# A change to a kernel

A Trainium2 kernel in Tile. Each change is traced through the code before it is run; then its result is given, and at the end why.

## The inputs

From the reference program:

~~~python
D_MODEL = 2048
BATCH = 1
SEQ = 1024
DEPTH = 1
CTX_LEN = 256
GRID_W = 64
N_DIR = 2
D_MIX = D_MODEL
SSD_WIDTH = D_MIX // 2
GDN_WIDTH = D_MIX - SSD_WIDTH
SSD_HEAD_DIM = 64
SSD_HEADS = SSD_WIDTH // SSD_HEAD_DIM
SSD_GROUPS = 2
SSD_HEADS_PER_GROUP = SSD_HEADS // SSD_GROUPS
SSD_STATE = 128
SSD_CONV_DIM = SSD_WIDTH + 2 * SSD_GROUPS * SSD_STATE
GDN_HEAD_DIM = 128
GDN_HEADS = GDN_WIDTH // GDN_HEAD_DIM
GDN_CONV_DIM = 3 * GDN_WIDTH
CONV_K = 5
CHUNK = 128
EPS = 1e-6
OFF_XBC = D_MIX
OFF_DT = OFF_XBC + SSD_CONV_DIM
OFF_QKV = OFF_DT + N_DIR * SSD_HEADS
OFF_BETA = OFF_QKV + GDN_CONV_DIM
OFF_ALPHA = OFF_BETA + N_DIR * GDN_HEADS
IN_DIM = OFF_ALPHA + N_DIR * GDN_HEADS
kernel_name = 'hybrid_ssd_gdn_prefix_dit'
_drawn_inputs = setup_inputs
def setup_inputs(seed: int = 0) -> dict:
    key = jax.random.key(seed)
    ks = jax.random.split(key, 20)
    f32 = jnp.float32
    def nrm(k, shape, s):
        return jax.random.normal(k, shape, f32) * s
    return {
        'x': nrm(ks[0], (BATCH, SEQ, D_MODEL), 1.0),
        'c': nrm(ks[1], (BATCH, D_MODEL), 1.0),
        'ctx': nrm(ks[2], (BATCH, CTX_LEN, D_MODEL), 1.0),
        'c_ctx': nrm(ks[3], (D_MODEL,), 1.0),
        'w_ada': nrm(ks[4], (DEPTH, D_MODEL, 3 * D_MODEL), 0.5 * D_MODEL ** -0.5),
        'b_ada': nrm(ks[5], (DEPTH, 3 * D_MODEL), 0.01),
        'pre_norm_w': 1.0 + nrm(ks[6], (DEPTH, D_MODEL), 0.05),
        'post_norm_w': 1.0 + nrm(ks[7], (DEPTH, D_MODEL), 0.05),
        'w_in': nrm(ks[8], (DEPTH, D_MODEL, IN_DIM), D_MODEL ** -0.5),
        'conv_ssd_w': nrm(ks[9], (DEPTH, CONV_K, SSD_CONV_DIM), CONV_K ** -0.5),
        'conv_ssd_b': nrm(ks[10], (DEPTH, SSD_CONV_DIM), 0.02),
        'conv_gdn_w': nrm(ks[11], (DEPTH, CONV_K, GDN_CONV_DIM), CONV_K ** -0.5),
        'ssd_a_log': jnp.log(jax.random.uniform(ks[12], (DEPTH, N_DIR, SSD_HEADS), f32, 1.0, 16.0)),
        'ssd_dt_bias': _dt_bias_init(ks[13], (DEPTH, N_DIR, SSD_HEADS)),
        'ssd_d': 1.0 + nrm(ks[14], (DEPTH, SSD_HEADS), 0.1),
        'ssd_norm_w': 1.0 + nrm(ks[15], (DEPTH, SSD_WIDTH), 0.05),
        'gdn_a_log': jnp.log(jax.random.uniform(ks[16], (DEPTH, N_DIR, GDN_HEADS), f32, 1.0, 16.0)),
        'gdn_dt_bias': _dt_bias_init(ks[17], (DEPTH, N_DIR, GDN_HEADS)),
        'gdn_norm_w': 1.0 + nrm(ks[18], (DEPTH, GDN_HEAD_DIM), 0.05),
        'w_out': nrm(ks[19], (DEPTH, D_MIX, D_MODEL), D_MIX ** -0.5),
    }
def setup_inputs(seed=0):
    import zlib
    import numpy as np
    out = dict(_drawn_inputs(seed))
    spreads = {}
    factors = {'ctx': 5.364,
     'c_ctx': 7.95,
     'b_ada': 4.902,
     'post_norm_w': 3.73,
     'conv_ssd_b': 7.994,
     'ssd_d': 4.766,
     'ssd_norm_w': 4.248,
     'gdn_norm_w': 7.333}
    for name, (base, spread) in spreads.items():
        noise = np.random.default_rng([zlib.crc32(name.encode()), seed]).standard_normal(out[name].shape)
        drawn = base * np.exp(spread * noise) if base else spread * noise
        out[name] = jnp.asarray(drawn.astype(out[name].dtype))
    for name, factor in factors.items():
        out[name] = (out[name] * factor).astype(out[name].dtype)
    return out
~~~

## The kernel

This version passes the check below. Parts that the changes do not touch are left out, as marked.

~~~python
from contextlib import ExitStack
import concourse.bass as bass
import concourse.tile as tile
from concourse import mybir
from concourse._compat import with_exitstack
F32 = mybir.dt.float32
F32R = mybir.dt.float32r
F16 = mybir.dt.float16
I32 = mybir.dt.int32
AF = mybir.ActivationFunctionType
ALU = mybir.AluOpType
P = 128
DM = 2048
KB = DM // P
KH = KB // 2
NL = 1024
NC = 256
T = NL + NC
NCH = T // P
NLC = NL // P
ROW = 64
EPS = 1e-6
NWO = 8
WB = 6
CHAIN, BACK, FORTH = 2500, 3200, 5500
# ... lines 26 to 30 left out
WO = DM // NWO
# ... lines 32 to 38 left out
class Layer:
    def __init__(self, ctx, tc, a, out):
        self.ctx, self.tc, self.nc, self.a, self.out = ctx, tc, tc.nc, a, out
        self.pool = lambda name, bufs=1, **kw: ctx.enter_context(tc.tile_pool(name=name, bufs=bufs, **kw))
# ... lines 43 to 51 left out
    def phase(self, **tags):
        if self.phase_pool is not None:
            self.phase_pool.close()
        self.phase_pool = ExitStack()
        self.phase_tags = tags
        self.psm = self.phase_pool.enter_context(self.tc.tile_pool(name="psm", bufs=1, space=bass.MemoryType.PSUM,
                                                                   reuse_waits="tile"))
    def ps(self, tag="m"):
        return self.psm.tile([P, 512], F32, tag=tag, name="ps_" + tag, bufs=self.phase_tags[tag])
    def psd(self):
        self.nd += 1
        if "e" in self.phase_tags and self.e_ok and self.nd % 3 == 0:
            return self.ps("e")
        return self.psum.tile([P, 512], F32, tag="d", name="ps_d", bufs=2)
# ... lines 66 to 72 left out
    def c(self, shape, name):
        return self.const.tile(shape, F32, tag=name, name=name)
    def m(self, shape, name):
        return self.mix_pool.tile(shape, F32, tag=name, name=name)
    def transpose(self, out, in_):
        n = in_.shape[0]
        self.clock += 110
        self.nc.tensor.transpose(out=out, in_=in_, identity=self.ident[:n, :n])
    def mm(self, out, lhsT, rhs, **kw):
        n = rhs.shape[-1] if len(rhs.shape) == 2 else rhs.shape[-1] * rhs.shape[-2]
        self.clock += 2 + n * (4 if rhs.dtype == F32 else 1) / 2.4
        self.nc.tensor.matmul(out=out, lhsT=lhsT, rhs=rhs, **kw)
    def mix(self, dense, lanes):
        self.lanes = [[lane, 0.0] for lane in lanes]
        self.dense_until = None
        alive = True
        while alive or self.lanes:
            moved = False
            for it in list(self.lanes):
                if it[1]() if callable(it[1]) else it[1] <= self.clock:
                    moved = True
                    try:
                        r = next(it[0])
                        it[1] = r if callable(r) else self.clock + r
                    except StopIteration:
                        self.lanes.remove(it)
            if alive and (self.dense_until is None or self.dense_until()):
                moved = True
                try:
                    self.dense_until = next(dense)
                except StopIteration:
                    alive = False
                if self.dense_until is not None:
                    self.blocked_at = self.clock
            if not moved:
                later = [it[1] for it in self.lanes if not callable(it[1])]
# ... lines 109 to 114 stand in the diff
        self.ones = self.c([P, P], "ones")
        self.mneg = self.m([P, 2, P], "mneg")
        nc.gpsimd.memset(self.ones, 1.0)
        self.causal(self.st)
        nc.gpsimd.memset(self.ident, 0.0)
        nc.gpsimd.affine_select(out=self.ident, in_=self.ident, compare_op=ALU.not_equal, fill=1.0,
# ... lines 121 to 128 left out
    def causal(self, pool):
        self.mask = self.mneg if pool is None else pool.tile([P, 2, P], F32, tag="mask", name="mask", bufs=1)
        for d, s in ((0, 1), (1, -1)):
            self.nc.gpsimd.affine_select(out=self.mask[:, d], in_=self.ones, compare_op=ALU.is_ge, fill=0.0,
                                         base=0, pattern=[[s, P]], channel_multiplier=-s)
    def pow_(self, out, in_, e):
        n = in_.shape[-1]
        self.nc.gpsimd.tensor_tensor(out=out, in0=in_, in1=e.to_broadcast([P, n]), op=ALU.pow)
    def scale_of(self, pool, ssq):
        nc = self.nc
        n = ssq.shape[-1]
# ... lines 140 to 147 left out
        h = pool.tile([P, 1], I32, tag="hexp", name="hexp", bufs=4)
        nc.vector.tensor_scalar(out=h, in0=s.bitcast(I32), scalar1=1, scalar2=EXP_BITS,
                                op0=ALU.logical_shift_right, op1=ALU.bitwise_and)
        t = pool.tile([P, 1], I32, tag="scl", name="scl", bufs=4)
        nc.vector.tensor_scalar(out=t, in0=h, scalar1=-1, scalar2=TOP_EXP << 23, op0=ALU.mult, op1=ALU.add)
        return t.bitcast(F32), h
    def kept_scale(self, pool, ssq, name):
        nc = self.nc
        t, n = self.c([P, 1], name), self.const.tile([P, 1], I32, tag="n" + name, name="n" + name)
        nc.vector.tensor_copy(out=t, in_=self.scale_of(pool, ssq)[0])
        nc.vector.tensor_scalar(out=n, in0=t.bitcast(I32), scalar1=-1, scalar2=(381 - TOP_EXP) << 23,
                                op0=ALU.mult, op1=ALU.add)
        return t, n
    def inverse_of(self, pool, h, n):
        t = pool.tile([P, 1], I32, tag="inv", name="inv", bufs=4)
        self.nc.vector.tensor_tensor(out=t, in0=h, in1=n, op=ALU.add)
        return t.bitcast(F32)
    def params(self):
# ... lines 166 to 188 left out
        pt = self.ps()
# ... lines 190 to 209 left out
        self.ssd_d = kept[:, 9:17]
# ... lines 211 to 216 left out
    def ada_pool(self, st):
        return st.enter_context(self.tc.tile_pool(name="ada", bufs=2, side="right", reuse_waits="tile"))
    def start(self):
        nc, a = self.nc, self.a
        self.ld = self.ctx_start.enter_context(self.tc.tile_pool(name="ld", bufs=1, side="right"))
        xs = ExitStack()
# ... lines 223 to 276 left out
        nc.scalar.copy(out=self.u16[0][k], in_=t)
# ... lines 278 to 280 left out
    def x_tiles(self, ld, ts):
        nc, a = self.nc, self.a
        for t in ts:
# ... lines 284 to 295 left out
            for g in range(4):
                pt = self.ps()
# ... lines 298 to 302 left out
    def ada_load(self, ld, col, n):
        ws = []
# ... lines 305 to 312 left out
        ps = self.ps()
# ... lines 314 to 322 left out
    def gate_rows(self):
        st = ExitStack()
# ... lines 325 to 328 left out
        ws = self.ada_load(ld, 2 * DM, 256)
        yield 12000
        for g in range(8):
            now, ws = ws, self.ada_load(ld, 2 * DM + (g + 1) * 256, 256) if g < 7 else None
# ... lines 333 to 335 left out
            self.mm(out=pg[0:1, 0:256], lhsT=self.sel[:, 0:1], rhs=row, start=True, stop=True)
# ... lines 337 to 340 left out
        r = [ld.tile([KB, P], F32, tag=f"gr{i}", name=f"gr{i}", bufs=1) for i in range(3)]
# ... lines 342 to 348 left out
    def ada_block(self, ld, j2):
        nc = self.nc
        pt = self.pss()
        for i in range(2):
            row = self.ada_cols(ld, self.ada_load(ld, (i * KB + 2 * j2) * P, 2 * P), 2 * P)
            for q in range(2):
                o = (2 * q + i) * 2
                nc.tensor.matmul(out=pt[:, o:o + 2], lhsT=row[:, q * P:(q + 1) * P], rhs=self.sel, start=True, stop=True)
        pc = ld.tile([P, 4, 2], F32, tag="pc", name="pc")
        nc.vector.tensor_copy(out=pc.rearrange("p a b -> p (a b)"), in_=pt[:, 0:8])
        for q in range(2):
            j = 2 * j2 + q
            sh, sc = self.sh[:, j], self.sc[:, j]
            nc.vector.tensor_scalar(out=sh, in0=pc[:, 2 * q], scalar1=self.b_ada[:, j:j + 1], scalar2=None, op0=ALU.add)
            nc.vector.tensor_scalar(out=sc, in0=pc[:, 2 * q + 1], scalar1=self.b_ada[:, KB + j:KB + j + 1], scalar2=None,
# ... lines 364 to 366 left out
            for s, lo, n in ((0, 0, NL), (1, NL, NC)):
# ... lines 368 to 370 left out
    def w_raw(self, col, n=P, spare=False):
        out = []
        for h in range(2):
# ... lines 374 to 379 left out
            out.append(w)
# ... lines 381 to 383 left out
        self.nc.sync.dma_start(out=w[:, :, o:o + n], in_=src.rearrange("(k p) n -> p k n", p=P))
    def w16_tile(self):
        return self.w_tile().rearrange("p k n -> p (k n)").bitcast(F16).rearrange("p (i k n) -> p i k n", i=2, n=P)
# ... lines 387 to 398 stand in the diff
        ssq = self.wp.tile([P, 2], F32, tag="wsq", name="wsq", bufs=4)
        for h in range(2):
            nc.scalar.activation(out=w16[h][:, 0], in_=w[h], func=AF.Square, accum_out=ssq[:, h:h + 1])
        yield 11000
        t, e = self.scale_of(self.wp, ssq)
        self.clock += 200
        for h in range(2):
            nc.scalar.activation(out=w16[h][:, 0], in_=w[h], func=AF.Copy, scale=t)
            for s in (slice(0, KH // 2), slice(KH // 2, KH)):
                nc.vector.scalar_tensor_tensor(out=w16[h][:, 1, s], in0=w[h][:, s], scalar=t, in1=w16[h][:, 0, s],
                                               op0=ALU.mult, op1=ALU.subtract)
        return w16, e
    def w_pairs(self, i):
        w16, t = yield from self.split_lane(self.w_raw(self.plan[i]))
        self.ahead = i, w16, self.inverse_of(self.wp, t, self.nus)
    def w_pair(self, i):
        yield lambda: self.ahead is not None
        at, w16, inv = self.ahead
        assert at == i
        self.ahead = None
        if i + 1 < len(self.plan):
            self.lanes.append([self.w_pairs(i + 1), self.clock])
        return w16, inv
    def products(self, ps, w16, k, lo, n):
        for i, (a, b) in enumerate(((0, 0), (0, 1), (1, 0))):
            self.nc.tensor.matmul(out=ps, lhsT=w16[k // KH][:, a, k % KH], rhs=self.u16[b][k][:, lo:lo + n],
                                  start=(k == 0 and i == 0), stop=(k == KB - 1 and i == 2))
    def group(self, w16, lo, n):
        ps = self.psd()[:, 0:n]
        for k in range(KB):
            for i, (a, b) in enumerate(((0, 0), (0, 1), (1, 0))):
                self.mm(out=ps, lhsT=w16[k // KH][:, a, k % KH], rhs=self.u16[b][k][:, lo:lo + n],
# ... lines 431 to 433 left out
    def z_evac(self, m, h, ps, inv):
# ... lines 435 to 437 left out
        if inv is not None:
            f = self.wp.tile([P, 1], F32, tag="hinv", name="hinv", bufs=4)
            nc.gpsimd.tensor_scalar(out=f, in0=inv, scalar1=0.5, scalar2=None, op0=ALU.mult)
        nc.scalar.activation(out=t, in_=ps, func=AF.Tanh, scale=f)
        nc.vector.scalar_tensor_tensor(out=t, in0=t, scalar=1.0, in1=ps, op0=ALU.add, op1=ALU.mult)
        nc.scalar.activation(out=t, in_=t, func=AF.Copy, scale=f)
# ... lines 444 to 447 left out
    def z_blocks(self, wt):
        ms = list(wt)
        pz = {(m, h): self.psd() if len(ms) == 1 else self.ps() for i, m in enumerate(ms) for h in range(2)}
# ... lines 451 to 457 left out
    def z_block(self, i, m):
        w, inv = yield from self.w_pair(i)
        for h in range(2):
            ps = yield from self.group(w, h * 512, 512)
            self.z_evac(m, h, ps, inv)
    def conv_block(self, i, taps, bias, ctx_too, pool=None):
        nc = self.nc
        w, inv = yield from self.w_pair(i)
# ... lines 466 to 495 left out
    def gates(self):
        nc, a = self.nc, self.a
        st = ExitStack()
        ld = st.enter_context(self.tc.tile_pool(name="gt", bufs=1, side="right", reuse_waits="tile"))
        t_ = lambda shape, name: ld.tile(shape, F32, tag=name, name=name)
# ... lines 501 to 506 left out
        bias, neg = t_([P, 48], "bias"), t_([P, 48], "neg")
# ... lines 508 to 513 left out
        for g, n in ((0, 8), (8, 2)):
            pt = self.ps()
# ... lines 516 to 524 left out
        be = t_([P, NCH, 16], "be")
# ... lines 526 to 549 left out
        self.gr = self.dram.tile([48, T], F32, tag="gr", name="gr")
        self.er = self.dram.tile([32, T], F32, tag="er", name="er")
        for d in range(2):
            rows = t_([48, T], f"rows{d}")
            for g, n in ((0, 4), (4, 4), (8, 2)):
                pt = self.ps()
# ... lines 556 to 565 left out
        pf, pb, pt = self.ps(), self.ps(), self.ps()
# ... lines 567 to 571 left out
        G = self.G = self.m([P, 48, NCH], "G")
# ... lines 573 to 582 left out
        self.dtw = self.m([P, 32, NCH], "dtw")
# ... lines 584 to 599 left out
    def gdn_post(self, h, qT, kT, vT):
        nc, sp = self.nc, self.gp
        t_ = lambda shape, name, **kw: sp.tile(shape, F32, tag=name, name=name, **kw)
# ... lines 603 to 606 left out
        for src, dst, o, g, n in ((kT, ktok, 0, 0, 4), (kT, ktok, 0, 4, 4), (kT, ktok, 0, 8, 2), (vT, vr, None, 0, 4),
                                  (vT, vr, None, 4, 4), (vT, vr, None, 8, 2), (qT, None, NCH, 0, 4), (qT, None, NCH, 4, 4)):
            yield 1800
            pt = self.ps()
# ... lines 611 to 616 left out
            if o is not None:
                for i in range(n):
                    sq = sp.tile([P, P], F16, tag="sq", name="sq", bufs=2)
# ... lines 620 to 648 left out
    def gdn_prep(self, h, D):
        nc, sp = self.nc, self.gp
        t_ = lambda shape, name, **kw: sp.tile(shape, F32, tag=name, name=name, **kw)
# ... lines 652 to 674 left out
    def invert_blocks(self, A):
        nc, sp = self.nc, self.gp
        t_ = lambda shape, name, **kw: sp.tile(shape, F32, tag=name, name=name, **kw)
        Q = 2 * NCH
# ... lines 679 to 701 left out
    def invert(self, A, xc):
        nc, sp = self.nc, self.gp
        t_ = lambda shape, name, **kw: sp.tile(shape, F32, tag=name, name=name, **kw)
        Q = 2 * NCH
# ... lines 706 to 722 left out
        B = lambda b: slice(32 * b, 32 * b + 32)
        pairs = [(0, 0, 1), (0, 2, 3), (1, 1, 0), (1, 3, 2)]
        D = (xt[:, f], xc[:, g])
# ... lines 726 to 730 left out
        nc.scalar.copy(out=vt, in_=v3(pv))
# ... lines 732 to 743 left out
        H = lambda b: slice(64 * b, 64 * b + 64)
# ... lines 745 to 763 left out
    def chain_start(self, h, D):
        nc, sp = self.nc, self.gp
        t_ = lambda shape, name, **kw: sp.tile(shape, F32, tag=name, name=name, **kw)
        D["o"] = t_([P, NLC, P], "o")
        D["ss"], D["s2"], D["si"] = t_([P, NLC], "ss"), t_([P, NLC], "s2"), t_([P, NLC], "si")
        D["passed"] = [0] * NLC
        iq = D["inv"][:, NCH:NCH + NLC]
# ... lines 771 to 773 left out
    def finish_pair(self, D, a, b):
        nc, sp, o, ss, s2, si = self.nc, self.gp, D["o"], D["ss"], D["s2"], D["si"]
        for c in (a, b):
            jk = sp.tile([P, P], F16, tag="jk", name="jk", bufs=2)
            nc.scalar.activation(out=jk, in_=o[:, c], func=AF.Square, accum_out=ss[:, c:c + 1])
        s = slice(a, b + 1, b - a)
# ... lines 780 to 783 left out
        nc.gpsimd.tensor_tensor(out=o[:, s], in0=o[:, s], in1=ss[:, s].unsqueeze(2).to_broadcast([P, 2, P]), op=ALU.mult)
    def gdn_chain(self, h, D, d):
        nc, sp = self.nc, self.gp
        t_ = lambda shape, name, **kw: sp.tile(shape, F32, tag=name, name=name, **kw)
        o, passed = D["o"], D["passed"]
        S = None
        order = ([8, 9] + list(range(8)), [9, 8] + list(range(7, -1, -1)))[d]
        def ahead(c):
            kc = D["kT"][:, c * P:(c + 1) * P]
            vq = t_([P, 4, P], f"vq{d}", bufs=2)
            if c >= NLC:
# ... lines 795 to 798 left out
        nxt = ahead(order[0])
        yield 3000
        for step in range(NCH):
            c = order[step]
            col = 32 + d * 8 + h
            lat = c < NLC
            kc, vq, at = nxt
# ... lines 806 to 808 left out
            else:
                self.mm(out=ps[:, 0:P], lhsT=kc, rhs=S, start=True, stop=True)
                if lat:
                    self.mm(out=ps[:, P:2 * P], lhsT=vq[:, 2], rhs=S, start=True, stop=True)
# ... lines 813 to 815 left out
                if lat:
# ... lines 817 to 820 left out
                    else:
                        nc.scalar.activation(out=o[:, c], in_=ps[:, P:2 * P], func=AF.Copy,
                                             scale=self.eG[:, col - 32, c:c + 1])
                yield CHAIN
            px = ps[:, 2 * P:3 * P]
            self.mm(out=px, lhsT=D["T"][:, d, c], rhs=r, start=True, stop=True)
            x = t_([P, P], f"r{d}")
            xw = t_([P, P], f"xw{d}", bufs=1)
            last = step == NCH - 1
            if not last:
                nc.vector.tensor_scalar(out=xw, in0=px, scalar1=D["pw"][:, d, c:c + 1], scalar2=None, op0=ALU.mult)
            if lat:
                nc.scalar.activation(out=x, in_=px, func=AF.Copy, scale=D["nb"][:, d, c:c + 1])
            yield CHAIN
# ... lines 835 to 840 stand in the diff
                else:
                    nc.vector.scalar_tensor_tensor(out=Sn, in0=S, scalar=self.cd[:, col, c:c + 1],
                                                   in1=pS, op0=ALU.mult, op1=ALU.add)
# ... lines 844 to 851 stand in the diff
                if passed[c] == 4 and passed[m] == 4:
                    self.finish_pair(D, min(c, m), max(c, m))
            yield CHAIN
    def gdn_end(self, h, D):
        nc, sp, o = self.nc, self.gp, D["o"]
        t_ = lambda shape, name, **kw: sp.tile(shape, F32, tag=name, name=name, **kw)
        y2 = t_([P, 2], "y2")
        for g in range(2):
            s = slice(g * 512, g * 512 + 512)
# ... lines 861 to 863 left out
            pt = self.ps(f"c{g}")
            for i in range(4):
                c = 4 * g + i
                self.transpose(pt[:, i * P:(i + 1) * P], o[:, c])
            nc.vector.scalar_tensor_tensor(out=z, in0=pt, scalar=self.gdn_nw, in1=z, op0=ALU.mult, op1=ALU.mult)
            nc.sync.dma_start(out=self.yd[8 + h][:, s], in_=z)
# ... lines 870 to 890 stand in the diff
            px = self.ps("x")
            for b in range(2):
# ... lines 893 to 906 stand in the diff
                nc.gpsimd.tensor_tensor(out=Hn, in0=H, in1=bc(self.cd[:, hs[d], c], PD), op=ALU.mult)
# ... lines 908 to 914 stand in the diff
            return y
        def before(c, H, y):
            po = self.ps("z")[:, 0:R * PD]
            for b in range(2):
                self.mm(out=po[:, b * P:(b + 1) * P], lhsT=H[:, 2 * b:2 * b + 2].rearrange("p r q -> p (r q)"),
                        rhs=CT[:, c * P:(c + 1) * P], start=True, stop=True)
            nc.vector.tensor_tensor(out=y, in0=po.rearrange("p (b t) -> p b t", t=P), in1=y, op=ALU.mult)
# ... lines 922 to 987 stand in the diff
        s = slice(hf * 512, hf * 512 + 512)
        if xT is None:
            yg = t_([P, 4, 512], "xs", bufs=2)
            y = [yg[:, b] for b in range(4)]
# ... lines 992 to 998 stand in the diff
            else:
                z = t_([P, 512], "zg", bufs=2)
                nc.sync.dma_start(out=z, in_=self.zd[4 * g + b][:, s])
            if xT is None:
                nc.sync.dma_start(out=y[b], in_=self.yr[4 * g + b][:, s])
            nc.vector.tensor_tensor(out=y[b], in0=y[b], in1=z, op=ALU.mult)
# ... lines 1005 to 1010 stand in the diff
        rs = t_([P, 4], "rs")
# ... lines 1012 to 1021 stand in the diff
            nc.vector.scalar_tensor_tensor(out=y[b], in0=y[b], scalar=self.ssd_nw[:, k:k + 1], in1=pb,
                                           op0=ALU.mult, op1=ALU.mult)
            if xT is None:
                p = sp.tile([P, 2, 512], F16, tag="p16", name="p16", bufs=1)
# ... lines 1026 to 1028 left out
            nc.scalar.copy(out=hi, in_=y[b])
            nc.vector.tensor_tensor(out=lo, in0=y[b], in1=hi, op=ALU.subtract)
            if xT is None:
                nc.sync.dma_start(out=self.y2[k][:, :, s], in_=p)
    def y16(self, k, i, s):
        j = (k + 8) % 16
        return self.U.bitcast(F16)[:, j, i * NL:(i + 1) * NL][:, s]
    def y_pairs(self):
        nc, sp = self.nc, self.sp
        for k in range(8, 16):
            for hf in range(2):
                s = slice(hf * 512, hf * 512 + 512)
                t = sp.tile([P, 512], F32, tag="zg", name="yl", bufs=2)
                nc.sync.dma_start(out=t, in_=self.yd[k][:, s])
                p = sp.tile([P, 2, 512], F16, tag="p16", name="p16", bufs=1)
                nc.scalar.activation(out=p[:, 0], in_=t, func=AF.Copy, scale=self.ys)
# ... lines 1045 to 1047 left out
    def y_load(self):
        for k in list(range(8, 16)) + list(range(4)):
            j = (k + 8) % 16
            self.nc.sync.dma_start(out=self.U.bitcast(F16)[:, j, 0:2 * NL].rearrange("p (i t) -> p i t", i=2),
                                   in_=self.y2[k])
    def wo_load(self, g):
        nc = self.nc
        ssq = self.wp.tile([P, 10], F32, tag="wosq", name="wosq", bufs=2)
# ... lines 1056 to 1062 stand in the diff
            ws = [None] * 4
        raw, n = {}, 0
        for i, q in enumerate((0, 1, 2, 3)):
            if ws[i] is None:
                d = 1 if g == 1 else 4
                raw[q] = [(k, k + d, self.U[:, 4 * q + k:4 * q + k + d, NL:NL + WO]) for k in range(0, 4, d)]
            else:
                raw[q] = [(0, 4, ws[i])]
            for lo, hi, r in raw[q]:
                nc.sync.dma_start(out=r, in_=self.a["w_out"][0, (4 * q + lo) * P:(4 * q + hi) * P, g * WO:(g + 1) * WO]
                                  .rearrange("(k p) n -> p k n", p=P))
                jk = (self.sp.tile([P, 512], F32, tag="zg", name="jkw", bufs=2) if g < 2 else
                      self.tmp.tile([P, 512], F32, tag="t", name="jkw")).bitcast(F16)[:, 0:(hi - lo) * WO]
                nc.scalar.activation(out=jk.rearrange("p (k n) -> p k n", n=WO), in_=r, func=AF.Square,
# ... lines 1077 to 1082 left out
    def wo_split(self, g, raw, sc, w16, qs=(2, 3, 0, 1)):
        nc = self.nc
        for q in qs:
            w = self.fp.tile([P, KH, P], F32, tag="wx", name="wx", bufs=4) if g % 2 else self.w_tile()
            w = w16[q] = w.rearrange("p k n -> p (k n)").bitcast(F16).rearrange("p (i k n) -> p i k n", i=2, n=WO)
            for lo, hi, r in raw[q]:
                nc.scalar.activation(out=w[:, 0, lo:hi], in_=r, func=AF.Copy, scale=sc)
                nc.vector.scalar_tensor_tensor(out=w[:, 1, lo:hi], in0=r, scalar=sc, in1=w[:, 0, lo:hi],
                                               op0=ALU.mult, op1=ALU.subtract)
    def wo_products(self, ps, w16, t):
        s = slice(t * P, (t + 1) * P)
        for i in range(KB):
            k = (i + 8) % 16
            for j, (p, q) in enumerate(((0, 0), (0, 1), (1, 0))):
                self.nc.tensor.matmul(out=ps, lhsT=self.y16(k, p, s), rhs=w16[k // 4][:, q, k % 4],
                                      start=(i == 0 and j == 0), stop=(i == KB - 1 and j == 2))
    def finish(self, first):
        nc, a, tc = self.nc, self.a, self.tc
        st = ExitStack()
        fp = self.fp = st.enter_context(tc.tile_pool(name="fin", bufs=1, side="right", reuse_waits="tile"))
        t_ = lambda shape, name, **kw: fp.tile(shape, F32, tag=name, name=name, **kw)
        w16, inv, banks, second = first
        for g in range(NWO):
# ... lines 1106 to 1111 left out
            if g == 0:
                ss = t_([P, NLC, 8], "sso")
                raw = [t_([P, DM], f"raw{t}") for t in range(NLC)]
                gp = t_([P, DM], "gp")
                nc.sync.dma_start(out=gp, in_=self.gpr.rearrange("k p -> (k p)").partition_broadcast(P))
            for t in range(NLC):
                ps = banks.get(t) if g == 0 else None
                if ps is None:
                    ps = self.psd()[:, 0:WO]
                    self.wo_products(ps, w16, t)
                jk = t_([P, WO], "jko", bufs=2)
                nc.scalar.activation(out=jk, in_=ps, func=AF.Square, scale=inv, accum_out=ss[:, t, g:g + 1])
                s = slice(g * WO, (g + 1) * WO)
                nc.vector.scalar_tensor_tensor(out=raw[t][:, s], in0=ps, scalar=inv, in1=gp[:, s],
                                               op0=ALU.mult, op1=ALU.mult)
                if g == NWO - 1:
# ... lines 1128 to 1131 left out
                    n = 512 if t == NLC - 1 else NL
                    for lo in range(0, DM, n):
                        if lo % NL == 0:
                            x = self.w_tile().rearrange("p k n -> p (k n)")
                            nc.sync.dma_start(out=x, in_=a["x"][0, t * P:(t + 1) * P, lo:lo + NL])
                        o = raw[t][:, lo:lo + n]
                        nc.vector.scalar_tensor_tensor(out=o, in0=o, scalar=r, in1=x[:, lo % NL:lo % NL + n],
# ... lines 1139 to 1146 left out
        st.close()
    def y_scale(self):
        nc = self.nc
        sq = self.c([P, 2], "sqy")
# ... lines 1151 to 1156 stand in the diff
        self.zd = [self.dram.tile([P, NL], F32, tag=f"zd{m}", name=f"zd{m}") for m in range(16)]
        self.yd = [self.dram.tile([P, NL], F32, tag=f"yd{m}", name=f"yd{m}") for m in range(16)]
        self.y2 = [self.dram.tile([P, 2, NL], F16, tag=f"y2{m}", name=f"y2{m}") for m in range(16)]
        self.yr = [self.dram.tile([P, NL], F32, tag=f"yr{m}", name=f"yr{m}") for m in range(8)]
        main = ExitStack()
        pool = lambda name, bufs: main.enter_context(tc.tile_pool(name=name, bufs=bufs))
        self.utp = self.pool("ut", 1)
        self.wp = self.pool("wp", 2)
        self.tmp = self.pool("tmp", 2)
        self.mix_pool = pool("mix", 1)
# ... lines 1167 to 1178 left out
        self.ctx_start = ExitStack()
        self.st = self.ctx_start.enter_context(tc.tile_pool(name="st", bufs=2, side="right"))
        self.phase(m=5)
        self.constants()
        wt = self.start()
        self.cv = pool("cv", 5)
# ... lines 1185 to 1191 stand in the diff
            i = 0
            for k, m in steps:
                if k == "W":
                    yield lambda: self.sp is not None
                    continue
                if k == "z":
                    yield from self.z_block(i, m)
                else:
                    blocks[k, m] = yield from (self.gdn_block if k == "g" else self.ssd_block)(i, m)
                done.add((k, m))
                i += 1
        def until(*what):
            return lambda: all(w in done for w in what)
        def heads_lane():
            yield 8000
            yield from self.gate_rows()
            yield 3000
            self.ctx_start.close()
            self.phase(m=2, c0=1, c1=1, e=1)
            self.gp = gp.enter_context(tc.tile_pool(name="gp", bufs=1, side="right", reuse_waits="tile"))
            for h in range(8):
                yield until(("g", 8 + h))
                yield until(("g", 16 + h))
                yield until(("g", h), *([("C", h - 2, 0), ("C", h - 2, 1)] if h > 1 else []))
                yield 3500
                ks = [blocks["g", m] for m in (h, 8 + h, 16 + h)]
                heads[h] = yield from self.gdn_post(h, *ks)
# ... lines 1219 to 1225 stand in the diff
        def chain_lane(d):
            for h in range(8):
                yield until(("I", h), *([("E", h - 1)] if h else []))
                if ("o", h) not in done:
                    self.chain_start(h, heads[h])
                    done.add(("o", h))
                yield from self.gdn_chain(h, heads[h], d)
                done.add(("C", h, d))
                if d == 0:
                    yield until(("C", h, 1))
                    self.live -= 1
                    if h == 7:
                        self.e_ok = False
# ... lines 1239 to 1270 stand in the diff
        wo16 = {}
        self.wo_split(0, raw, sc, wo16)
        self.z_blocks({7: (w16, inv7)})
        self.y_load()
        w16 = wo16
        second = self.wo_load(1)
# ... lines 1277 to 1284 stand in the diff
        self.finish((w16, inv, banks, second))
        self.phase_pool.close()
@with_exitstack
def hybrid_layer_kernel(ctx, tc, a, out):
    Layer(ctx, tc, a, out).build()
_INS = ['x', 'c', 'ctx', 'c_ctx', 'w_ada', 'b_ada', 'pre_norm_w', 'post_norm_w', 'w_in', 'conv_ssd_w', 'conv_ssd_b',
        'conv_gdn_w', 'ssd_a_log', 'ssd_dt_bias', 'ssd_d', 'ssd_norm_w', 'gdn_a_log', 'gdn_dt_bias', 'gdn_norm_w',
        'w_out']
def kernel(**inputs):
# ... lines 1294 to 1296 left out
    from concourse.bass_utils import run_bass_kernel_spmd as _run
    nc = _bacc.Bacc("TRN2", target_bir_lowering=False, num_devices=1)
    arrays, args = {}, {}
    for name in _INS:
        v = _np.ascontiguousarray(inputs[name])
        arrays[f"in_{name}_dram"] = v
        args[name] = nc.dram_tensor(f"in_{name}_dram", v.shape, mybir.dt.from_np(v.dtype), kind="ExternalInput").ap()
    out = nc.dram_tensor("out_0_dram", (1, NL, DM), F32, kind="ExternalOutput").ap()
# ... lines 1305 to 1308 left out
~~~

## The check

Each version is built for the chip and then run in the instruction-level simulator with its race detector on. The run must end, and the outputs must be finite and agree with the reference within bounds. A version can fail by a data race, a semaphore race, a deadlock, NaN or inf, wrong values, a read of memory that it has not written, or a refusal by the build. The simulator fills memory that was never written with NaN and refuses most reads of bytes that still belong to an earlier tile. Tile gives a tile its slot at its first write; tiles of one tag take their slots in the order in which the code first writes them, while other ready work may be reordered; a deadlock over slots is found when the kernel is built.

## Change 1, to the kernel above

~~~diff
--- before.py
+++ after.py
@@ -109,6 +109,12 @@
                 assert later, "the lanes wait for each other"
                 self.idle += min(later) - self.clock
                 self.clock = min(later)
+    def at_once(self, lane):
+        while True:
+            try:
+                next(lane)
+            except StopIteration as e:
+                return e.value
     def constants(self):
         nc = self.nc
         self.ident = self.c([P, P], "ident")
@@ -387,12 +393,7 @@
     def w_tile(self):
         return self.wp.tile([P, KH, P], F32, tag="w", name="w", bufs=WB)
     def split(self, w, n=P):
-        it = self.split_lane(w, n)
-        while True:
-            try:
-                next(it)
-            except StopIteration as e:
-                return e.value
+        return self.at_once(self.split_lane(w, n))
     def split_lane(self, w, n=P):
         nc = self.nc
         w16 = [self.w16_tile()[:, :, :, 0:n] for _ in range(2)]
@@ -835,6 +836,10 @@
             if not last:
                 pS = ps[:, 3 * P:4 * P]
                 self.mm(out=pS, lhsT=vq[:, 1], rhs=xw, start=True, stop=True)
+            if lat:
+                po = ps[:, 2 * P:3 * P]
+                self.mm(out=po, lhsT=at, rhs=x, start=True, stop=True)
+            if not last:
                 Sn = t_([P, P], f"S{d}", bufs=2)
                 if step == 0:
                     nc.vector.tensor_scalar(out=Sn, in0=pS, scalar1=-1.0, scalar2=None, op0=ALU.mult)
@@ -844,8 +849,6 @@
                 S = Sn
                 nxt = ahead(order[step + 1])
             if lat:
-                po = ps[:, 2 * P:3 * P]
-                self.mm(out=po, lhsT=at, rhs=x, start=True, stop=True)
                 nc.vector.tensor_tensor(out=o[:, c], in0=po, in1=o[:, c], op=ALU.add)
                 passed[c] += 1
                 m = NLC - 1 - c
@@ -870,21 +873,22 @@
             nc.scalar.activation(out=o[:, 4 * g:4 * g + 4].rearrange("p c k -> p (c k)"), in_=z, func=AF.Square,
                                  accum_out=y2[:, g:g + 1])
         nc.gpsimd.tensor_tensor(out=self.ysq[:, h:h + 1], in0=y2[:, 0:1], in1=y2[:, 1:2], op=ALU.add)
-    def ssd_quarter(self, Q, xT, BT, CT):
+    def b_tokens(self, BT):
+        t_ = lambda shape, name, **kw: self.sp.tile(shape, F32, tag=name, name=name, **kw)
+        btok = t_([P, NCH, P], "btok", bufs=2)
+        for g, n in ((0, 4), (4, 4), (8, 2)):
+            yield 1500
+            pt = self.ps("y")
+            for i in range(n):
+                self.transpose(pt[:, i * P:(i + 1) * P], BT[:, (g + i) * P:(g + i + 1) * P])
+            self.nc.scalar.copy(out=btok[:, g:g + n].rearrange("p c k -> p (c k)"), in_=pt[:, 0:n * P])
+        return btok
+    def ssd_quarter(self, Q, xT, BT, CT, btok):
         nc, sp = self.nc, self.sp
         t_ = lambda shape, name, **kw: sp.tile(shape, F32, tag=name, name=name, **kw)
         R, PD = 4, 64
         hs = [slice(d * 16 + Q * R, d * 16 + Q * R + R) for d in range(2)]
         bc = lambda ap, n: ap.unsqueeze(2).to_broadcast([P, R, n])
-        if Q % 2 == 0:
-            self.btok = t_([P, NCH, P], "btok")
-            for g, n in ((0, 4), (4, 4), (8, 2)):
-                yield 1500
-                pt = self.ps("y")
-                for i in range(n):
-                    self.transpose(pt[:, i * P:(i + 1) * P], BT[:, (g + i) * P:(g + i + 1) * P])
-                nc.scalar.copy(out=self.btok[:, g:g + n].rearrange("p c k -> p (c k)"), in_=pt[:, 0:n * P])
-        btok = self.btok
         h4 = lambda ap: ap.rearrange("p (r q) -> p r q", q=PD)
         xs = t_([P, NCH, R, PD], "xs", bufs=2)
         def xtok(c):
@@ -893,14 +897,13 @@
                 self.transpose(px[:, b * P:(b + 1) * P], xT[b][:, c * P:(c + 1) * P])
             nc.scalar.copy(out=xs[:, c], in_=h4(px[:, 0:2 * P]))
         def scaled(d, c):
-            xd = t_([P, R, PD], "xd", bufs=3)
-            for r in range(R):
-                nc.scalar.activation(out=xd[:, r], in_=xs[:, c, r], func=AF.Copy, scale=self.dtw[:, hs[d].start + r, c:c + 1])
+            xd = t_([P, R, PD], "xd", bufs=2)
+            nc.gpsimd.tensor_tensor(out=xd, in0=xs[:, c], in1=bc(self.dtw[:, hs[d], c], PD), op=ALU.mult)
             return xd
         def state(d, c, H, xd):
             pst = self.ps("h")[:, 0:R * PD]
             self.mm(out=pst, lhsT=btok[:, c], rhs=xd.rearrange("p r q -> p (r q)"), start=True, stop=True)
-            Hn = t_([P, R, PD], f"H{d}", bufs=2)
+            Hn = t_([P, R, PD], f"H{d}", bufs=2 - d)
             if H is None:
                 nc.scalar.copy(out=Hn, in_=h4(pst))
             else:
@@ -908,7 +911,7 @@
                 nc.vector.tensor_tensor(out=Hn, in0=h4(pst), in1=Hn, op=ALU.add)
             return Hn
         def decays(d, c):
-            y = t_([P, 2, P], f"y{d}", bufs=3)
+            y = t_([P, 2, P], f"y{d}", bufs=2)
             for j in range(2):
                 nc.sync.dma_start(out=y[64 * j:64 * j + 64],
                                   in_=self.er[hs[d], c * P:(c + 1) * P].rearrange("(b j) t -> j b t", j=2)[j].partition_broadcast(64))
@@ -922,66 +925,73 @@
             return y
         def within(c):
             s = slice(c * P, (c + 1) * P)
-            E = t_([P, 2, R, P], "E", bufs=2)
+            E, E1 = t_([P, R, P], "E", bufs=3), t_([P, R, P], "E1")
             for d in range(2):
-                nc.sync.dma_start(out=E[:, d], in_=self.gr[hs[d], s].partition_broadcast(P))
+                nc.sync.dma_start(out=(E, E1)[d], in_=self.gr[hs[d], s].partition_broadcast(P))
             for d in range(2):
-                for r in range(R):
-                    j = d * 16 + Q * R + r
-                    nc.scalar.activation(out=E[:, d, r], in_=E[:, d, r], func=AF.Identity, bias=self.G[:, j, c:c + 1])
-            nc.vector.copy_predicated(out=E[:, 0], mask=self.mask[:, 1].bitcast(I32).unsqueeze(1).to_broadcast([P, R, P]), data=E[:, 1])
-            nc.scalar.activation(out=E[:, 0], in_=E[:, 0], func=AF.Exp)
-            nc.vector.copy_predicated(out=E[:, 0], mask=self.ident.bitcast(I32).unsqueeze(1).to_broadcast([P, R, P]),
+                nc.gpsimd.tensor_tensor(out=(E, E1)[d], in0=(E, E1)[d], in1=bc(self.G[:, hs[d], c], P), op=ALU.add)
+            nc.vector.copy_predicated(out=E, mask=self.mask[:, 1].bitcast(I32).unsqueeze(1).to_broadcast([P, R, P]), data=E1)
+            nc.scalar.activation(out=E, in_=E, func=AF.Exp)
+            nc.vector.copy_predicated(out=E, mask=self.ident.bitcast(I32).unsqueeze(1).to_broadcast([P, R, P]),
                                       data=bc(self.dts[:, Q * R:Q * R + R, c], P))
+            return E
+        def weigh(c, E):
+            s = slice(c * P, (c + 1) * P)
             pc = self.ps("x")[:, 0:P]
             self.mm(out=pc, lhsT=BT[:, s], rhs=CT[:, s], start=True, stop=True)
-            nc.vector.tensor_tensor(out=E[:, 0], in0=E[:, 0], in1=pc.unsqueeze(1).to_broadcast([P, R, P]), op=ALU.mult)
-            return E
-        order = [9, 8, 7, 6, 5, 4, 3, 2, 1, 0]
-        xtok(order[0])
-        H, xd, y = None, scaled(1, order[0]), None
-        yield 3000
-        for i, c in enumerate(order):
-            if i < NCH - 1:
-                xtok(order[i + 1])
-                yn = decays(1, order[i + 1]) if order[i + 1] < NLC else None
-            if c < NLC:
-                before(c, H, y)
-                for b in range(2):
-                    xo = xT[b][:, c * P:(c + 1) * P]
-                    nc.vector.scalar_tensor_tensor(out=xo, in0=xo, scalar=self.ssd_d[:, 2 * Q + b:2 * Q + b + 1],
-                                                   in1=y[:, b], op0=ALU.mult, op1=ALU.add)
-            if i < NCH - 1:
-                H = state(1, c, H, xd)
-                y = yn
-                xd = scaled(1, order[i + 1]) if i < NCH - 2 else None
-            yield BACK
-        order = [8, 9, 0, 1, 2, 3, 4, 5, 6, 7]
-        H, xd, y, E = None, scaled(0, order[0]), None, None
-        yield 1500
-        for i, c in enumerate(order):
-            s = slice(c * P, (c + 1) * P)
-            if i < NCH - 1:
-                En = within(order[i + 1]) if order[i + 1] < NLC else None
-                yn = decays(0, order[i + 1]) if order[i + 1] < NLC else None
-            if c < NLC:
-                before(c, H, y)
-                for b in range(2):
-                    nc.gpsimd.tensor_tensor(out=xT[b][:, s], in0=y[:, b], in1=xT[b][:, s], op=ALU.add)
-                py = self.ps("y")
-                for r in range(R):
-                    o = r % 2 * PD
-                    self.mm(out=py[o:o + PD, r // 2 * P:r // 2 * P + P], lhsT=xs[:, c, r], rhs=E[:, 0, r],
-                            start=True, stop=True)
-                for b in range(2):
-                    nc.vector.tensor_tensor(out=xT[b][:, s], in0=py[:, b * P:(b + 1) * P], in1=xT[b][:, s], op=ALU.add)
-            if i < NCH - 1:
-                H = state(0, c, H, xd)
-                y, E = yn, En
-                xd = scaled(0, order[i + 1]) if i < NCH - 2 else None
-            yield FORTH if c < NLC else BACK
-        for b in range(2 if Q < 2 else 0):
-            nc.sync.dma_start(out=self.yr[2 * Q + b], in_=xT[b][:, 0:NL])
+            nc.vector.tensor_tensor(out=E, in0=E, in1=pc.unsqueeze(1).to_broadcast([P, R, P]), op=ALU.mult)
+        def backward():
+            order = [9, 8, 7, 6, 5, 4, 3, 2, 1, 0]
+            xtok(order[0])
+            H, xd, y = None, scaled(1, order[0]), None
+            yield 3000
+            for i, c in enumerate(order):
+                if i < NCH - 1:
+                    xtok(order[i + 1])
+                    yn = decays(1, order[i + 1]) if order[i + 1] < NLC else None
+                if c < NLC:
+                    before(c, H, y)
+                    for b in range(2):
+                        xo = xT[b][:, c * P:(c + 1) * P]
+                        nc.vector.scalar_tensor_tensor(out=xo, in0=xo, scalar=self.ssd_d[:, 2 * Q + b:2 * Q + b + 1],
+                                                       in1=y[:, b], op0=ALU.mult, op1=ALU.add)
+                if i < NCH - 1:
+                    H = state(1, c, H, xd)
+                    y = yn
+                    xd = scaled(1, order[i + 1]) if i < NCH - 2 else None
+                yield BACK
+        def forward():
+            order = [8, 9, 0, 1, 2, 3, 4, 5, 6, 7, None, None]
+            H, xd, y = None, scaled(0, order[0]), None
+            Es = [None, None]
+            yield 1500
+            for i, c in enumerate(order[:NCH]):
+                n, n2 = order[i + 1:i + 3]
+                lat = lambda c: c is not None and c < NLC
+                Es.append(within(n2) if lat(n2) else None)
+                yn = decays(0, n) if lat(n) else None
+                if lat(c):
+                    s = slice(c * P, (c + 1) * P)
+                    before(c, H, y)
+                    for b in range(2):
+                        nc.gpsimd.tensor_tensor(out=xT[b][:, s], in0=y[:, b], in1=xT[b][:, s], op=ALU.add)
+                    py = self.ps("y")
+                    for r in range(R):
+                        o = r % 2 * PD
+                        self.mm(out=py[o:o + PD, r // 2 * P:r // 2 * P + P], lhsT=xs[:, c, r], rhs=Es[i][:, r],
+                                start=True, stop=True)
+                    for b in range(2):
+                        nc.vector.tensor_tensor(out=xT[b][:, s], in0=py[:, b * P:(b + 1) * P], in1=xT[b][:, s], op=ALU.add)
+                if i < NCH - 1:
+                    H = state(0, c, H, xd)
+                    y = yn
+                    xd = scaled(0, n) if i < NCH - 2 else None
+                if lat(n):
+                    weigh(n, Es[i + 1])
+                yield FORTH if i else BACK
+            for b in range(2 if Q < 2 else 0):
+                nc.sync.dma_start(out=self.yr[2 * Q + b], in_=xT[b][:, 0:NL])
+        return backward(), forward()
     def ssd_norm(self, g, hf, xT):
         nc, sp = self.nc, self.sp
         t_ = lambda shape, name, **kw: sp.tile(shape, F32, tag=name, name=name, **kw)
@@ -992,7 +1002,7 @@
         else:
             y = [x[:, s] for x in xT]
         pn = self.pss()
-        sq = t_([P, 512], "sqs")
+        sq = t_([P, 512], "E1")
         for b in range(4):
             if 4 * g + b == 7:
                 z = self.z7[hf]
@@ -1005,6 +1015,7 @@
             nc.scalar.activation(out=z if b else sq, in_=y[b], func=AF.Square)
             if b:
                 nc.vector.tensor_tensor(out=sq, in0=sq, in1=z, op=ALU.add)
+        yield 8000
         for c in range(4):
             nc.tensor.matmul(out=pn[:, c:c + 1], lhsT=sq[:, c * P:(c + 1) * P], rhs=self.ones[:, 0:1],
                              start=True, stop=True)
@@ -1012,10 +1023,14 @@
         nc.vector.tensor_scalar(out=rs, in0=pn[:, 0:4], scalar1=1.0 / 512, scalar2=EPS, op0=ALU.mult, op1=ALU.add)
         self.pow_(rs, rs, self.mhalf)
         nc.gpsimd.tensor_scalar(out=rs, in0=rs, scalar1=self.ys, scalar2=None, op0=ALU.mult)
+        dgs = []
+        for i in range(4):
+            dg = t_([P, P], "dg", bufs=4)
+            nc.vector.tensor_scalar(out=dg, in0=self.ident, scalar1=rs[:, i:i + 1], scalar2=None, op0=ALU.mult)
+            dgs.append(dg)
+        yield 6000
         pb = self.ps("h")
-        for i in range(4):
-            dg = t_([P, P], "dg", bufs=2)
-            nc.vector.tensor_scalar(out=dg, in0=self.ident, scalar1=rs[:, i:i + 1], scalar2=None, op0=ALU.mult)
+        for i, dg in enumerate(dgs):
             nc.tensor.matmul(out=pb[:, i * P:(i + 1) * P], lhsT=self.ones, rhs=dg, start=True, stop=True)
         for b in range(4):
             k = 4 * g + b
@@ -1056,7 +1071,7 @@
         quarter = lambda w: w.rearrange("p k n -> p (k n)").rearrange("p (k n) -> p k n", n=WO)
         if g == 0:
             yb = self.sp.tile([P, 2, 4, WO], F32, tag="xs", name="wr", bufs=2)
-            ws = [yb[:, 0], yb[:, 1]] + [self.sp.tile([P, 4, WO], F32, tag="E", name="wr", bufs=2) for _ in range(2)]
+            ws = [yb[:, 0], yb[:, 1]] + [self.sp.tile([P, NCH, P], F32, tag="btok", name="wr", bufs=2).rearrange("p c k -> p (c k)")[:, 0:4 * WO].rearrange("p (k n) -> p k n", n=WO) for _ in range(2)]
         elif g == 1:
             ws = [None] * 2 + [quarter(self.w_tile()) for _ in range(2)]
         else:
@@ -1151,6 +1166,7 @@
         jk8 = self.c([P, 8], "jk8")
         nc.scalar.activation(out=jk8, in_=self.ssd_nw, func=AF.Square, scale=(512.0 ** 0.5) * 1.01, accum_out=sq[:, 0:1])
         nc.vector.tensor_reduce(out=sq[:, 1:2], in_=self.ysq[:, 0:8], axis=mybir.AxisListType.X, op=ALU.add)
+        yield 5000
         self.ys, self.nys = self.kept_scale(self.wp, sq, "ys")
     def build(self):
         tc = self.tc
@@ -1185,7 +1201,7 @@
         self.z_blocks(wt)
         self.gates()
         blocks, heads, done = {}, {}, set()
-        gp, sp = ExitStack(), ExitStack()
+        gp, sp, forth = ExitStack(), ExitStack(), {}
         self.live = 0
         self.sp = None
         def dense():
@@ -1219,7 +1235,7 @@
                 self.live -= 1
                 yield from self.gdn_prep(h, heads[h])
                 self.live -= 1
-                yield 34000
+                yield 40000
                 yield from self.invert(heads[h]["T"], heads[h]["xc"])
                 yield 2000
                 done.add(("I", h))
@@ -1239,32 +1255,41 @@
                     yield until(("z", 8 + h)) if h >= 4 else 0
                     yield from self.gdn_end(h, heads[h])
                     done.add(("E", h))
-        def quarters_lane():
+        def back_lane():
             yield until(("E", 7))
             yield until(("s", 1))
             gp.close()
-            self.phase(x=1, y=2, z=1, h=1)
+            self.phase(x=2, y=1, z=1, h=1)
             self.sp = sp.enter_context(tc.tile_pool(name="sp", bufs=1, side="right", reuse_waits="tile"))
             self.causal(None)
-            self.y_scale()
+            yield from self.y_scale()
             for Q in range(4):
-                yield until(*[("s", m) for m in (2 * Q, 2 * Q + 1, 8 + Q // 2, 10 + Q // 2)])
-                if Q == 3:
-                    for m in range(2):
-                        yield 6000
-                        self.ssd_norm(0, m, None)
-                    yield 6000
-                yield 3000
-                yield from self.ssd_quarter(Q, [blocks["s", 2 * Q + b] for b in range(2)], blocks["s", 8 + Q // 2],
-                                            blocks["s", 10 + Q // 2])
+                yield until(*[("s", m) for m in (2 * Q, 2 * Q + 1, 8 + Q // 2, 10 + Q // 2)],
+                            *([("F", Q - 2)] if Q > 1 else []))
+                yield 2500
+                if Q % 2 == 0:
+                    btok = yield from self.b_tokens(blocks["s", 8 + Q // 2])
+                    yield 2000
+                back, forth[Q] = self.ssd_quarter(Q, [blocks["s", 2 * Q + b] for b in range(2)], blocks["s", 8 + Q // 2],
+                                                  blocks["s", 10 + Q // 2], btok)
+                yield from back
+                done.add(("B", Q))
                 if Q == 0:
                     self.y_pairs()
+            yield until(("F", 2))
+            for m in range(2):
+                yield from self.ssd_norm(0, m, None)
+        def forth_lane():
+            for Q in range(4):
+                yield until(("B", Q))
+                yield from forth[Q]
+                done.add(("F", Q))
                 if Q < 2:
                     self.live -= 2 + (Q == 1)
         def first_weights():
             yield from self.w_pairs(0)
         with tc.manual_schedule(engines={mybir.EngineType.PE}):
-            self.mix(dense(), [chain_lane(0), chain_lane(1), heads_lane(), quarters_lane(), first_weights()])
+            self.mix(dense(), [chain_lane(0), chain_lane(1), heads_lane(), forth_lane(), back_lane(), first_weights()])
         at, w16, inv7 = self.ahead
         raw, wsq0 = self.wo_load(0)
         sc, inv = self.wo_scale(wsq0)
@@ -1277,8 +1302,8 @@
         banks = {}
         for t in range(7):
             if t % 4 == 0:
-                self.ssd_norm(1, t // 4, [blocks["s", 4 + b] for b in range(4)])
-            banks[t] = (self.psd() if t in (0, 1) else self.ps("--xyzhy"[t]))[:, 0:WO]
+                self.at_once(self.ssd_norm(1, t // 4, [blocks["s", 4 + b] for b in range(4)]))
+            banks[t] = (self.psd() if t in (0, 1) else self.ps("--xyzhx"[t]))[:, 0:WO]
             self.wo_products(banks[t], w16, t)
         sp.close()
         main.close()
~~~

### Trace

1. Hunks in order.
- `at_once`: new helper that drains a generator; `split` uses it.
- `gdn_chain`: matmul into `po` (`ps[:, 2P:3P]`) moves ahead of the `Sn` update.
- `b_tokens`: split out, tag "btok" bufs 1→2, PSUM "y".
- `scaled`: GpSimd `tensor_tensor`, "xd" bufs 3→2.
- `state`: "H0" bufs 2, "H1" bufs 1.
- `decays`: "y0", "y1" bufs 3→2.
- `within`: "E" [P,4,128] bufs 3, "E1" bufs 1, GpSimd add; `weigh` split off, PSUM "x".
- `backward`, `forward`: two generators; E is made two steps ahead.
- `ssd_norm`: `sq` takes tag "E1", two yields, "dg" bufs 4.
- `wo_load`: `ws[2]`, `ws[3]` take tag "btok".
- `y_scale`: yield added.
- `build`: `back_lane`, `forth_lane`, phase x=2, y=1, banks "--xyzhx".

2. `gdn_chain`. `po` is the region of `px`. Readers `xw` and `x` are traced before the `yield CHAIN`, so the overwrite still follows them. `at` was unpacked at the top of the step, and the matmul now precedes `nxt = ahead(...)`. Tile tracks the `ps` tile, so the Vector read of `pS` is ordered after both matmuls. Values are unchanged.

3. "H1" with one slot. `Hn = t_([P, R, PD], f"H{d}", bufs=2 - d)` gives bufs=1 for d=1. Run `backward`:
- i=0, c=9: `state(1, 9, None, xd)` executes `nc.scalar.copy(out=Hn, in_=h4(pst))`. Tile A takes the only "H1" slot.
- i=1, c=8: c is not below NLC, so there is no `before`. `state(1, 8, A, xd)` makes tile B of the same tag. Its first write is `nc.gpsimd.tensor_tensor(out=Hn, in0=H, in1=bc(self.cd[:, hs[d], c], PD), op=ALU.mult)`.

Can B get a slot? B gets it at this first write. The slot is free only after A is released, and the release depends on all accessors of A. The last accessor of A is this same instruction, through `in0=H`. So the instruction needs the slot to start, and the slot is freed only once the instruction has finished.

Does any line avoid the cycle? The diff shows `if H is None: ... else:` followed directly by that line (907) and then `nc.vector.tensor_tensor(out=Hn, in0=h4(pst), in1=Hn, op=ALU.add)`. No line rebinds `Hn` to `H`, and `t_` calls `sp.tile` afresh each time. The tag string is "H1" on every call with d=1. With bufs=2, B took the second slot while A was read; with bufs=1 no second slot exists. The `reuse_waits="tile"` option is not described in the Trainium skill, but no wait policy can order a write after a release that needs the write's own instruction. This is a slot cycle, met at Q=0, i=1, on every schedule, and found at build.

"H0" keeps 2 slots: each update reads one and writes the other. Only one `forward` runs at a time, because `forth_lane` is sequential.

4. "xd", bufs 2, now shared by both lanes. Each lane holds one `xd` across its yield: it is written at the end of step i and read by the matmul in `state` at step i+1. With backward(Q+1) and forward(Q) interleaved, two are live. In a step, `state` reads the lane's own `xd` before `scaled` makes the next, so the count peaks at two. If a new tile takes any free slot, this fits. Under a strict rotation, two consecutive steps of one lane would land on the other lane's unread tile; BACK=3200 against FORTH=5500 makes such double steps occur. The allocation policy is not fixed by the printed lines, so this is at most a second, possible slot cycle, later than step 3.

5. "y0", "y1", bufs 2. At step i, `yn` is loaded while `y` is live: two tiles. `y` is last read in step i, and the next `decays` comes in step i+1, reusing that slot. Two slots suffice.

6. "E" ring. `Es=[None, None]` covers c=8, 9. i=0 appends `within(0)` as `Es[2]`; i=1 appends `within(1)` and weighs `Es[2]` with n=0; i=2 appends `within(2)`, reads `Es[2]` for c=0, weighs `Es[3]` with n=1. Live at i=2: `Es[2..4]`, three tiles. At i=3, `Es[5]` reuses the slot of `Es[2]`, read at i=2. At i=7, n2=`order[9]`=7; i=8 has n=7, n2=None; i=9 slices `order[10:12]` as None, None and reads `Es[9]` for c=7. Index and weighing match, each E weighed once before use.

7. "E1" with `sq`. `sq` holds the single slot across `yield 8000` while forward(3) may call `within`. Its E1 DMA waits for the `pn` matmuls that read `sq`. PE is in manual order, so the question is whether a PE instruction traced inside that gap depends on the blocked E. An E made at step i is first touched by `weigh` at step i+1 (Vector) and by the `py` matmuls at step i+2, at least 11000 later on the clock, after the `pn` matmuls at 8000. The Vector `weigh` may be reordered. PE order closes without a cycle on these counts, though the margin is thin.

8. New operands. GpSimd `scaled` reads `xs` and `dtw`; the add reads E and `G`. All are SBUF, so the no-PSUM rule in the Trainium skill, "PSUM — Partial Sum Buffer", is kept. Shapes: `bc(dtw[:, hs[d], c], 64)` is [128,4,64], `bc(G[:, hs[d], c], 128)` is [128,4,128].

9. `xs`, `btok`, `xT` across lanes. forward(Q) starts after ("B", Q), so all `xs` chunks are written. backward(Q) waits for ("F", Q-2), freeing one of two `xs` slots. `btok` has two tiles, Q=0 and Q=2. `ssd_norm(0, m, None)` takes an "xs" slot after ("F", 2), beside xs of Q=3, and reads `yr[0..3]`, written at the ends of forward(0) and forward(1). `wo_load(0)` views 1024 of 1280 columns of two "btok" tiles after the mix ends; the DMA writes that view before it is read.

10. PSUM. The phase total stays 5 banks (2+1+1+1). "--xyzhx" gives t=2..6 the tags x, y, z, h, x: two x tiles in two slots, one y. Tiles "x", "z", "h", "y" inside the lanes are written and read within one step. `ssd_norm(1, 1, ...)` at t=4 uses "h" before `banks[5]` takes it. `self.ys` is set before its users, since `y_scale` finishes first. "dg" holds four tiles in four slots. The SBUF total cannot be formed, since pool contents are left out.

11. Weighing. The certain fault is step 3: the GpSimd multiply in `state(1, 8, ...)` reads the one "H1" tile and first-writes its successor. The "xd" question in step 4 is only possible and is of the same kind. No simulation is reached, so races and values do not arise. The forecast is a slot deadlock reported at build.

Verdict before the run: it deadlocks (chance of passing: 4 in 100).

### Result

The version deadlocked.

~~~text
DeadlockException: Deadlock detected!
Tile y1_15785 (needed by I-15786, InstDMACopy from kernel.py::916) is waiting for a slot of tag 'y1' (without tag= or offset=, a tile's tag is its name) of pool 'sp' (bufs=2); all of that tag's slots are held by y1_15706, y1_15735.
Tile E_16359 (needed by I-16361, InstDMACopy from kernel.py::930) is waiting for a slot of tag 'E' (without tag= or offset=, a tile's tag is its name) of pool 'sp' (bufs=3); all of that tag's slots are held by E_16178, E_16230, E_16300.
Tile y0_16368 (needed by I-16369, InstDMACopy from kernel.py::916) is waiting for a slot of tag 'y0' (without tag= or offset=, a tile's tag is its name) of pool 'sp' (bufs=2); all of that tag's slots are held by y0_16239, y0_16309.
Tile E1_16450 (needed by I-16452, InstDMACopy from kernel.py::930) is waiting for a slot of tag 'E1' (without tag= or offset=, a tile's tag is its name) of pool 'sp' (bufs=1); all of that tag's slots are held by E1_16360.
Tile H1_15711 (needed by I-15712, InstTensorTensor from kernel.py::910) is waiting for a slot of tag 'H1' (without tag= or offset=, a tile's tag is its name) of pool 'sp' (bufs=1); all of that tag's slots are held by H1_15683.
Tile w_15871 (needed by I-15874, InstActivation from kernel.py::402) is waiting for a slot of tag 'w' (without tag= or offset=, a tile's tag is its name) of pool 'wp' (bufs=6); all of that tag's slots are held by w_15416, w_15417, w_15565, w_15566, w_15867, w_15869.
Tile zg_19065 (needed by I-19066, InstDMACopy from kernel.py::1011) is waiting for a slot of tag 'zg' (without tag= or offset=, a tile's tag is its name) of pool 'sp' (bufs=2); all of that tag's slots are held by zg_19054, zg_19059.
If the tiles on a line above must be live at the same time, raise bufs= for their tag or give some of them another tag.
  line 1330, in kernel: with _tile.TileContext(nc) as tc:
~~~

## Why change 1 failed

Another version passed the same check. Against the failing version:

~~~diff
--- before.py
+++ after.py
@@ -903,7 +903,7 @@
         def state(d, c, H, xd):
             pst = self.ps("h")[:, 0:R * PD]
             self.mm(out=pst, lhsT=btok[:, c], rhs=xd.rearrange("p r q -> p (r q)"), start=True, stop=True)
-            Hn = t_([P, R, PD], f"H{d}", bufs=2 - d)
+            Hn = H if d and H is not None else t_([P, R, PD], f"H{d}", bufs=2 - d)
             if H is None:
                 nc.scalar.copy(out=Hn, in_=h4(pst))
             else:
~~~

The cause is `Hn = t_([P, R, PD], f"H{d}", bufs=2 - d)`, which leaves tag "H1" one slot. In `backward`, c=9 fills H1_15683 by `nc.scalar.copy(out=Hn, in_=h4(pst))`. At c=8, `nc.gpsimd.tensor_tensor(out=Hn, in0=H, ...)` (I-15712) first-writes H1_15711 while reading H1_15683. By Tile's allocation rule a tile takes its slot at its first write, and a slot is released only after all accessors of its holder. I-15712 is such an accessor, so it waits on itself; the message shows H1_15711 waiting on the slot held by H1_15683. In the passing kernel the same multiply stood under `bufs=2`, so the new state took the second slot.

The other waits likely follow from it. y1_15706 and y1_15735 are released only after `before(c, H, y)`, which needs the blocked state. With PE in manual order, later matmuls likely stall behind it and hold the "w", "E", "y0", "E1" and "zg" slots.

The repair, `Hn = H if d and H is not None else t_(...)`, updates the backward state in place, so one "H1" tile serves the whole quarter. This cures the cycle: the multiply and the add are elementwise over the same region, and Tile orders them after the matmuls that read `H`.

On a chip. The build stops while the instructions are being ordered, so no program exists and nothing reaches a chip.

The trace in hindsight. Step 3 decided it: the GpSimd multiply reads the only "H1" tile and first-writes its successor, which the message confirms with H1_15711, I-15712 and H1_15683. Step 7 is wrong in two details: `within` itself already touches E at step i, with its add, its `copy_predicated` calls and its Exp, and step i=0 yields BACK, so the E made there is read by the `py` matmuls 3200 + 5500 = 8700 later, not at least 11000. As 8700 is still past 8000, its conclusion stands. The second, possible fault in step 4, a cycle over "xd" with two slots, does not occur: "xd" is absent from the message, and the passing version keeps `bufs=2` and builds. The thin margin on "E1" in step 7 is also settled, since the passing version keeps that sharing and builds. Step 10 left the SBUF total open, because the pool contents are not printed.

To carry over. When a change lowers `bufs` of a tag to 1, check whether any instruction reads the old tile of that tag while first writing the new one, as a loop-carried state update does; with one slot that instruction waits on itself, and a second slot, another tag for one of the tiles or an in-place update cures it.
